# A change to a kernel

A Trainium2 kernel in raw Bass. Each change is traced through the code before it is run; then its result is given, and at the end why.

## The inputs

From the reference program:

~~~python
D_MODEL = 1024
BATCH = 1
SEQ = 512
DEPTH = 1
CONV_CH = D_MODEL
CONV_WIDTH = 31
HEAD_DIM = 64
N_Q_HEADS = D_MODEL // HEAD_DIM
N_KV_HEADS = N_Q_HEADS // 8
GROUP = N_Q_HEADS // N_KV_HEADS
WINDOW = 128
ROT_DIM = HEAD_DIM // 4
ROPE_THETA = 500000.0
W_CONV_COLS = 2 * CONV_CH
W_Q_COLS = N_Q_HEADS * HEAD_DIM
W_KV_COLS = N_KV_HEADS * HEAD_DIM
W_GATE_COLS = 2 * D_MODEL
IN_COLS = W_CONV_COLS + W_Q_COLS + 2 * W_KV_COLS + W_GATE_COLS
N_EXPERTS = 32
TOP_K = 4
D_EXPERT = D_MODEL
SWIGLU_LIMIT = 7.0
SWIGLU_ALPHA = 1.702
EXPERT_BLOCK = 128
RMS_EPS = 1e-5
LN_EPS = 1e-5
kernel_name = "hybrid_conformer_swa_sink_moe_block"
F32 = jnp.float32
_drawn_inputs = setup_inputs
def setup_inputs(seed: int = 0) -> dict:
    key = jax.random.key(seed)
    ks = jax.random.split(key, 20)
    L, D, C, E, F = DEPTH, D_MODEL, CONV_CH, N_EXPERTS, D_EXPERT
    nrm = lambda k, shape, fan: jax.random.normal(k, shape, F32) * (fan ** -0.5)
    x = jax.random.normal(ks[0], (BATCH, SEQ, D), F32)
    positions = jnp.broadcast_to(jnp.arange(SEQ, dtype=jnp.int32), (BATCH, SEQ))
    return {
        "x": x,
        "positions": positions,
        "g_mix_norm": 1.0 + 0.02 * jax.random.normal(ks[1], (L, D), F32),
        "w_in": nrm(ks[2], (L, D, IN_COLS), D),
        "w_dw": nrm(ks[3], (L, CONV_WIDTH, C), CONV_WIDTH),
        "b_dw": 0.01 * jax.random.normal(ks[4], (L, C), F32),
        "g_conv_ln": 1.0 + 0.02 * jax.random.normal(ks[5], (L, C), F32),
        "b_conv_ln": 0.01 * jax.random.normal(ks[6], (L, C), F32),
        "w_conv_out": nrm(ks[7], (L, C, D), C),
        "attn_sinks": 0.5 * jax.random.normal(ks[8], (L, N_Q_HEADS), F32),
        "w_attn_out": nrm(ks[9], (L, N_Q_HEADS * HEAD_DIM, D), N_Q_HEADS * HEAD_DIM),
        "w_out": nrm(ks[10], (L, D, D), D),
        "g_ffn_norm": 1.0 + 0.02 * jax.random.normal(ks[11], (L, D), F32),
        "w_router": nrm(ks[12], (L, D, E), D),
        "b_router": 0.01 * jax.random.normal(ks[13], (L, E), F32),
        "w_mlp1": nrm(ks[14], (L, E, D, 2 * F), D),
        "b_mlp1": 0.01 * jax.random.normal(ks[15], (L, E, 2 * F), F32),
        "w_mlp2": nrm(ks[16], (L, E, F, D), F),
        "b_mlp2": 0.01 * jax.random.normal(ks[17], (L, E, D), F32),
        "g_final": 1.0 + 0.02 * jax.random.normal(ks[18], (D,), F32),
    }
def setup_inputs(seed=0):
    import zlib
    import numpy as np
    out = dict(_drawn_inputs(seed))
    spreads = {}
    factors = {'b_conv_ln': 2.803, 'attn_sinks': 5.901, 'b_mlp1': 8.0, 'b_mlp2': 8.0, 'g_final': 2.906}
    for name, (base, spread) in spreads.items():
        noise = np.random.default_rng([zlib.crc32(name.encode()), seed]).standard_normal(out[name].shape)
        drawn = base * np.exp(spread * noise) if base else spread * noise
        out[name] = __import__('jax').numpy.asarray(drawn.astype(out[name].dtype))
    for name, factor in factors.items():
        out[name] = (out[name] * factor).astype(out[name].dtype)
    return out
~~~

## The kernel

This version passes the check below. Parts that the changes do not touch are left out, as marked.

~~~python
from contextlib import ExitStack
import numpy as np
import concourse.bass as bass
from concourse import mybir
F32 = mybir.dt.float32
F32R = mybir.dt.float32r
BF16 = mybir.dt.bfloat16
I32 = mybir.dt.int32
ALU = mybir.AluOpType
ACT = mybir.ActivationFunctionType
AX = mybir.AxisListType
P = 128
D = 1024
SEQ = 512
TT = SEQ // P
# ... lines 16 to 25 left out
E = 32
TOPK = 4
CAP = 96
G = 32
NG = CAP // G
FC = 256
LIMIT = 7.0
ALPHA = 1.702
MORE = (SEQ * TOPK) // CAP
NSLOT = 4
LIST = 3
# ... lines 37 to 46 left out
K_ID, K_MEAN, K_ONE, K_ROT, K_MASK = 0, 128, 256, 384, 512
# ... lines 48 to 51 left out
K_P = K_ROW + NG
K_E = K_P + 1
K_W = K_E + E
# ... lines 55 to 60 left out
TWO_PI = 2.0 * np.pi
PI_A = 6.28125
PI_B = float(np.floor((TWO_PI - PI_A) * 2**20) / 2**20)
PI_C = float(TWO_PI - PI_A - PI_B)
# ... lines 65 to 70 stand in the diff
    def __init__(self, eng, sem):
        self.eng, self.sem, self.n = eng, sem, 0
    def add(self, ins):
        ins.then_inc(self.sem, 1)
        self.n += 1
    def sync(self, back=0, base=0):
        self.eng.wait_ge(self.sem, base + self.n - back)
    def link(self, ins, base=0):
        self.add(ins)
        self.sync(0, base)
def at(ap3, i):
    return ap3[:, bass.ds(i, 1), :].rearrange("p a n -> p (a n)")
def halves(ap, n):
    return ap.rearrange("p (a n) -> p a n", n=n)
# ... lines 85 to 87 left out
def dense_half(nc, t):
    bank = t.bank
    ident = t.kf[:, K_ID:K_ID + P]
    eps = t.eps[:, 0:1]
    with nc.Block() as block:
        @block.sync
        def _(sp):
            sp.dma_start(t.kf[:, :], t.d_kf).then_inc(t.s_const, 16)
# ... lines 96 to 99 left out
            with sp.Fori(1, C_KV // NSLOT) as r:
                for s in range(NSLOT):
                    sp.wait_ge(t.s_prod, (r - 1) * NSLOT + s + 1)
                    sp.dma_start(t.wring[:, s, :], t.d_dense[bass.ds(r * NSLOT + s, 1)].rearrange("a p n -> (a p) n")).then_inc(t.s_w[s], 16)
# ... lines 104 to 108 left out
            with sp.Fori(C_GATE // NSLOT + 1, N_CHUNK // NSLOT) as r:
                for s in range(NSLOT):
                    sp.wait_ge(t.s_prod, (r - 1) * NSLOT + s)
                    sp.dma_start(t.wring[:, s, :], t.d_dense[bass.ds(r * NSLOT + s, 1)].rearrange("a p n -> (a p) n")).then_inc(t.s_w[s], 16)
# ... lines 113 to 117 left out
            for j in range(4):
                sp.dma_start(t.w2[:, j, :, :], t.d_w2[0, j * FC:(j + 1) * FC, :].rearrange("(a p) n -> p a n", p=P)).then_inc(t.s_w2[j], 16)
# ... lines 120 to 123 left out
                sp.wait_ge(t.s_u2, j + 1)
                sp.dma_start(t.d_u2[j * P:(j + 1) * P, :], t.u2[:, j, :]).then_inc(t.s_u2out, 16)
            sp.wait_ge(t.s_list, 1)
# ... lines 127 to 138 stand in the diff
            pool.memset(t.kT[:, :, 0:WIN], 0.0).then_inc(t.s_zero, 1)
            pool.memset(t.v[:, 0, :], 0.0).then_inc(t.s_zero, 1)
            def zero_rows():
# ... lines 142 to 144 left out
                pool.dma_start(t.d_acc[SEQ:SEQ + P, :], t.zrow[:, :]).then_inc(t.s_scat, 48)
            def weight_rest(slot, hi, count):
                pool.wait_ge(t.s_whi, count)
                pool.tensor_tensor(t.wlo[:, slot, :], t.wring[:, slot, :], hi.bitcast(F32), ALU.subtract).then_inc(t.s_wlo, 1)
            def rest(x, hi, lo, k, count):
                pool.wait_ge(t.s_hi, count)
                pool.tensor_tensor(lo[:, k, :], x[:, k, :], hi[:, k, :].bitcast(F32), ALU.subtract).then_inc(t.s_lo, 1)
# ... lines 152 to 158 left out
            with pool.Fori(1, C_KV // NSLOT) as r:
# ... lines 160 to 175 left out
        def _(act):
# ... lines 177 to 181 left out
            def weight_upper(slot, hi, loaded):
                act.wait_ge(t.s_w[slot], loaded)
                act.activation(hi, t.wring[:, slot, :], ACT.Copy).then_inc(t.s_whi, 1)
# ... lines 185 to 192 left out
            for k in range(KB):
                act.wait_ge(t.s_uT, k + 1)
                act.activation(t.u_hi[:, k, :], t.uT[:, k, :], ACT.Copy).then_inc(t.s_hi, 1)
            act.wait_ge(t.s_ang, 2)
            act.activation(t.sin[:, :], t.ang[:, :], ACT.Sin).then_inc(t.s_rope, 1)
            act.activation(t.cos[:, :], t.cos[:, :], ACT.Sin, bias=t.kf[:, K_HALFPI:K_HALFPI + 1], scale=-1.0).then_inc(t.s_rope, 1)
            with act.Fori(0, C_Q // NSLOT) as r:
                for s in range(NSLOT):
                    act.wait_ge(t.s_prod, r * 4 + s + 1)
                    if s % 2 == 0:
                        act.activation(t.cT[:, bass.ds(r * 2 + s // 2, 1), HALO:CW].rearrange("p a n -> p (a n)"), bank[s][:, :], ACT.Copy).then_inc(t.s_evac, 1)
# ... lines 204 to 206 left out
            with act.Fori(0, KB // NSLOT) as r:
                for s in range(NSLOT):
                    act.wait_ge(t.s_prod, r * 4 + s + C_Q + 1)
                    act.activation(at(t.qT, r * 4 + s), bank[s][:, :], ACT.Copy).then_inc(t.s_evac, 1)
                    weight_upper((s + 2) % 4, upper(t, s), (r + C_Q // 4 + (s + 2) // 4) * 16 + 16)
            for n, out in ((C_KV, t.kT[:, 0, WIN:]), (C_KV + 1, t.kT[:, 1, WIN:]), (C_KV + 2, t.vT[:, :])):
                act.wait_ge(t.s_prod, n + 1)
                act.activation(out, bank[n % NSLOT][:, :], ACT.Copy).then_inc(t.s_evac, 1)
                m = n + 2 if n + 2 < SKIP else n + 3
                weight_upper(m % NSLOT, upper(t, m), 16 * loads(m))
            for n in range(C_GATE, C_COUT):
# ... lines 218 to 224 left out
                if i == 0:
                    act.wait_ge(t.s_vt, 1)
                    act.activation(t.v[:, 1:, :], halves(bank[4][:, :], P), ACT.Copy).then_inc(t.s_v, 1)
# ... lines 228 to 237 left out
            for k in range(KB):
                act.wait_ge(t.s_ln, k + 1)
                act.activation(t.cv_hi[:, k, :], t.cv[:, k, :], ACT.Copy).then_inc(t.s_hi, 1)
# ... lines 241 to 251 left out
            for u in range(NU):
# ... lines 253 to 255 left out
                act.activation(t.pT[:, 0, :, :], halves(bank[4][:, :], P), ACT.Copy).then_inc(t.s_ept0, 1)
                act.wait_ge(t.s_pv, u + 1)
                act.activation(heads_of(t.o_hi, u), halves(bank[6][:, 0:2 * WIN], WIN), ACT.Copy).then_inc(t.s_eo, 1)
# ... lines 259 to 265 left out
            n = C_AOUT + 1
            act.wait_ge(t.s_prod, used(n - 2))
            weight_upper(n % NSLOT, upper(t, n), 16 * loads(n))
# ... lines 269 to 274 stand in the diff
                k = n - C_AOUT - 2
                if k < KB:
                    act.wait_ge(t.s_merge, KB + k + 1)
                    act.activation(t.mix_hi[:, k, :], t.mix[:, k, :], ACT.Copy).then_inc(t.s_hi, 1)
# ... lines 279 to 285 left out
            for j in range(TT):
                act.wait_ge(t.s_ut, 2 * j + 1)
                act.activation(t.u2T[:, 0:4, j * P:(j + 1) * P], halves(bank[2 * (j % 2)][:, :], P), ACT.Copy).then_inc(t.s_eut0, 1)
# ... lines 289 to 292 left out
        def _(pe):
# ... lines 294 to 319 left out
            for n in range(C_GATE, C_COUT):
# ... lines 321 to 338 left out
                if i >= I_MEAN:
                    for j in range(2 * (i - I_MEAN), 2 * (i - I_MEAN) + 2):
# ... lines 341 to 345 left out
                        pe.matmul(bank[4 + j % 2][:, :], t.kf[:, K_ROT:K_ROT + P], src, start=True, stop=True).then_inc(t.s_swap, 1)
# ... lines 347 to 425 left out
            for k in range(KB):
                for j in range(TT):
                    mm = pe.matmul(bank[4][E * j:E * (j + 1), 0:P], t.wr[:, k * E:(k + 1) * E], t.u2T[:, k, j * P:(j + 1) * P],
# ... lines 429 to 431 left out
            pe.transpose(bank[5][:, 0:P], t.lT[:, :], ident).then_inc(t.s_route, 1)
            pe.wait_ge(t.s_sel, 1)
            selb = t.selb[:, :, :]
            pe.matmul(halves(bank[6][:, 0:TT * E], E), t.kb[:, B_TRI:B_TRI + P], selb, start=True, stop=False)
            for j in range(TT - 1):
                for i in range(j + 1, TT):
                    mm = pe.matmul(bank[6][:, i * E:(i + 1) * E], t.kb[:, B_ONE:B_ONE + P], t.selb[:, j, :], start=False, stop=(j == TT - 2))
            mm.then_inc(t.s_route, 1)
            for j in range(TT):
                mm = pe.matmul(bank[7][:, 0:E], t.kb[:, B_ONE:B_ONE + P], t.selb[:, j, :], start=(j == 0), stop=(j == TT - 1))
# ... lines 442 to 455 stand in the diff
        def _(dve):
            step = Chain(dve, t.s_dve)
            dve.memset(t.eps[:, :], EPS).then_inc(t.s_eps, 1)
            for k in range(1, KB, 2):
                dve.wait_ge(t.s_xT[k // 2], 16)
                dve.tensor_tensor(t.uT[:, k, :], t.xT[:, k, :], t.xT[:, k, :], ALU.mult).then_inc(t.s_sqodd, 1)
# ... lines 462 to 464 left out
            for k in range(KB):
                dve.scalar_tensor_tensor(t.uT[:, k, :], t.xT[:, k, :], t.chan[:, V_GMIX + k:V_GMIX + k + 1], t.rstd[:, :],
                                         ALU.mult, ALU.mult).then_inc(t.s_uT, 1)
            step.link(dve.tensor_copy(t.kb[:, :], t.kb32[:, :]))
            step.link(dve.tensor_copy(t.ang[:, :], t.pos_i[:, :]))
            step.link(dve.tensor_scalar(t.ang[:, :], t.ang[:, :], t.kf[:, K_FREQ:K_FREQ + 1], None, ALU.mult))
            step.link(dve.tensor_scalar(t.cos[:, :], t.ang[:, :], 1.0 / TWO_PI, ROUND, ALU.mult, ALU.add))
            step.link(dve.tensor_scalar(t.cos[:, :], t.cos[:, :], ROUND, None, ALU.subtract))
            for part in (PI_A, PI_B, PI_C):
                step.link(dve.scalar_tensor_tensor(t.ang[:, :], t.cos[:, :], -part, t.ang[:, :], ALU.mult, ALU.add))
            step.link(dve.tensor_scalar(t.ang[:, :], t.ang[:, :], 3.1415925, -3.1415925, ALU.min, ALU.max))
            dve.tensor_scalar(t.cos[:, :], t.ang[:, :], -1.0, None, ALU.mult).then_inc(t.s_ang, 1)
# ... lines 477 to 479 left out
            with dve.Fori(0, KB) as i:
# ... lines 481 to 499 left out
                dve.sem_inc(t.s_gated, 1)
            dve.wait_ge(t.s_stat, 2)
            for k in range(KB):
                dve.tensor_tensor(t.cv[:, k, :], t.cv[:, k, :], bank[6][:, :], ALU.subtract).then_inc(t.s_cent, 1)
            dve.wait_ge(t.s_rope, 2)
            dve.wait_ge(t.s_evac, C_KV + KV)
            for i in range(KB + KV):
# ... lines 507 to 512 left out
                if i == 2 * (I_VAR - I_MEAN) - 1:
# ... lines 514 to 516 left out
                    for k in range(KB):
                        dve.tensor_tensor(t.cv[:, k, :], t.cv[:, k, :], t.rstd[:, :], ALU.mult).then_inc(t.s_lnt, 1)
# ... lines 519 to 522 left out
            for k in range(KB):
                step.sync(KB - 1 - k)
                dve.tensor_tensor(t.cv[:, k, :], t.cv[:, k, :], t.xT[:, k, :], ALU.mult).then_inc(t.s_ln, 1)
# ... lines 526 to 542 left out
            def output_rest(u):
                dve.wait_ge(t.s_eo, u + 1)
                dve.tensor_tensor(heads_of(t.o_lo, u), halves(bank[6][:, 0:2 * WIN], WIN), heads_of(t.o_hi, u).bitcast(F32), ALU.subtract).then_inc(t.s_olo, 1)
            def gate_conv(k):
                dve.wait_ge(t.s_prod, used(C_COUT + k))
                dve.tensor_tensor(t.mix[:, k, :], bank[7][:, :], t.gates[:, k, :], ALU.mult).then_inc(t.s_merge, 1)
            def probabilities(u):
# ... lines 550 to 555 left out
                dve.sem_inc(t.s_prob, 1)
# ... lines 557 to 559 left out
            for u in range(NU):
# ... lines 561 to 563 left out
                dve.tensor_copy(t.pT[:, 1, :, :], halves(bank[5][:, :], P)).then_inc(t.s_ept1, 1)
# ... lines 565 to 572 left out
            for k in range(KB):
                dve.wait_ge(t.s_prod, used(C_AOUT + k))
                step.link(dve.tensor_tensor(t.odd[:, :], bank[(C_AOUT + k) % NSLOT][:, :], t.gates[:, KB + k, :], ALU.mult))
                dve.tensor_tensor(t.mix[:, k, :], t.mix[:, k, :], t.odd[:, :], ALU.add).then_inc(t.s_merge, 1)
                dve.wait_ge(t.s_merge, KB + k + 1)
            dve.wait_ge(t.s_x, 16)
            dve.wait_ge(t.s_prod, used(N_CHUNK - 1))
            for j in range(TT):
# ... lines 581 to 587 stand in the diff
                dve.scalar_tensor_tensor(t.u2[:, j, :], t.h[:, j, :], t.ss[:, j:j + 1], t.gffn[:, :], ALU.mult, ALU.mult).then_inc(t.s_u2, 1)
            for j in range(TT):
                dve.wait_ge(t.s_ut, 2 * j + 2)
                dve.tensor_copy(t.u2T[:, 4:8, j * P:(j + 1) * P], halves(bank[2 * (j % 2) + 1][:, :], P)).then_inc(t.s_eut1, 1)
            dve.wait_ge(t.s_route, 1)
            dve.tensor_scalar(t.lT[:, :], bank[4][:, 0:P], t.chan[:, V_BR:V_BR + 1], None, ALU.add).then_inc(t.s_lt, 1)
            dve.wait_ge(t.s_route, 2)
            step.link(dve.tensor_copy(t.logits[:, :, :], halves(bank[5][:, 0:P], E)))
# ... lines 596 to 598 left out
            dve.tensor_scalar(t.nv1[:, :].unsqueeze(2), t.top[:, :, 0:1], -1.0, None, ALU.mult).then_inc(t.s_top, 1)
            v4 = t.top[:, :, TOPK - 1:TOPK].to_broadcast([P, TT, E])
# ... lines 601 to 603 left out
            step.link(dve.tensor_scalar(t.room[:, :], t.room[:, :], -1.0, float(TOPK), ALU.mult, ALU.add))
            for j in range(TT):
                step.add(dve.tensor_tensor_scan(t.rank[:, j, :], t.kf[:, K_ONE:K_ONE + E], t.tie[:, j, :], 0.0, ALU.mult, ALU.add))
            step.sync()
            step.link(dve.tensor_tensor(t.rank[:, :, :], t.rank[:, :, :], t.room[:, :].unsqueeze(2).to_broadcast([P, TT, E]), ALU.is_le))
            step.link(dve.tensor_tensor(t.tie[:, :, :], t.tie[:, :, :], t.rank[:, :, :], ALU.mult))
# ... lines 610 to 612 left out
            step.link(dve.tensor_tensor(t.gate[:, :, :], t.gexp[:, :, :], t.sel[:, :, :], ALU.mult))
            step.link(dve.tensor_reduce(t.room[:, :], t.gate[:, :, :], AX.X, ALU.add))
            step.link(dve.reciprocal(t.room[:, :], t.room[:, :]))
            dve.tensor_tensor(t.gate[:, :, :], t.gate[:, :, :], t.room[:, :].unsqueeze(2).to_broadcast([P, TT, E]), ALU.mult).then_inc(t.s_gate, 1)
            dve.wait_ge(t.s_route, 4)
            step.link(dve.tensor_scalar(t.tie[:, :, :], t.sel[:, :, :], -UNROUTED, UNROUTED, ALU.mult, ALU.add))
            step.add(dve.tensor_tensor(t.place[:, :, :], halves(bank[6][:, 0:TT * E], E), t.tie[:, :, :], ALU.add))
            step.link(dve.tensor_copy(t.cnt[:, :], bank[7][:, 0:E]))
            step.link(dve.tensor_scalar(t.more[:, :], t.cnt[:, :], float(CAP), None, ALU.is_gt))
            for m in range(2, -(-SEQ // CAP)):
                step.link(dve.scalar_tensor_tensor(t.more[:, :], t.cnt[:, :], float(CAP * m), t.more[:, :], ALU.is_gt, ALU.add))
            step.link(dve.tensor_tensor_scan(t.run[:, :], t.kf[:, K_ONE:K_ONE + E], t.more[:, :], 0.0, ALU.mult, ALU.add))
            extra, own, before, isx = (t.tmp[:, c:c + 1] for c in range(4))
            pnum = t.kf[:, K_P:K_P + 1]
            step.link(dve.tensor_scalar(extra, pnum, float(E), None, ALU.subtract))
            step.add(dve.tensor_scalar(isx, pnum, float(E), None, ALU.is_ge))
            step.link(dve.tensor_scalar(t.below[:, :], t.run[:, :], extra, None, ALU.is_le))
            step.link(dve.tensor_reduce(own, t.below[:, :], AX.X, ALU.add))
            step.link(dve.tensor_tensor(t.below[:, :], t.below[:, :], t.more[:, :], ALU.mult))
            step.link(dve.tensor_reduce(before, t.below[:, :], AX.X, ALU.add))
            step.link(dve.tensor_scalar(own, own, float(E - 1), pnum, ALU.min, ALU.subtract))
            step.link(dve.tensor_tensor(own, own, isx, ALU.mult))
            step.add(dve.tensor_scalar(t.listcol[:, 0:1], own, pnum, None, ALU.add))
# ... lines 636 to 642 stand in the diff
            step.link(dve.tensor_reduce(own, t.below[:, :], AX.X, ALU.add))
            step.link(dve.tensor_tensor(own, own, extra, ALU.subtract))
            step.link(dve.tensor_scalar(t.listcol[:, 2:3], own, 0.0, None, ALU.max))
            dve.sem_inc(t.s_list, 1)
            dve.tensor_scalar(t.diag[:, :], ident, extra, None, ALU.mult).then_inc(t.s_diag, 1)
            for j in range(TT):
                step.add(dve.tensor_copy(t.bring[:, j, :, 0:3], t.kb[:, B_TOK + 3 * j:B_TOK + 3 * j + 3].unsqueeze(1).to_broadcast([P, E, 3])))
            dve.wait_ge(t.s_gate, 1)
            dve.wait_ge(t.s_route, 5)
            step.add(dve.tensor_copy(t.gT[:, :], bank[5][:, P:2 * P]))
            step.link(dve.tensor_copy(t.bring[:, :, :, 3], t.gate[:, :, :]))
            dve.sem_inc(t.s_gT, 1)
            step.link(dve.tensor_tensor(t.gate[:, :, :], t.gate[:, :, :], t.bring[:, :, :, 3], ALU.subtract))
# ... lines 656 to 694 stand in the diff
                pool.sem_inc(t.s_go, 1)
                gather()
                for g in range(NG):
                    pool.wait_ge(t.s_ysb, i * NG + g + 2)
                    pool.wait_ge(t.s_sidx, i + 1)
                    pool.sem_inc(t.s_go, 1)
                    pool.indirect_dma_start(out=t.d_acc4, out_offset=bass.IndirectOffsetOnAxis(ap=t.sidx[:, g:g + 1], axis=0), in_=t.ysb[:, g, :],
                                            in_offset=None, compute_op=ALU.add).then_inc(t.s_scat, 16)
            pool.wait_ge(t.s_gather, n * 16 + 16)
# ... lines 704 to 721 stand in the diff
                    if g < NG - 1:
                        act.wait_ge(t.s_y, i * (NG - 1) + g + 1)
# ... lines 724 to 734 stand in the diff
                for g in range(NG):
                    for j in range(TT):
                        pe.matmul(bank[5][:, 8 * g:8 * g + 6], t.hot[:, j, g * P:(g + 1) * P], t.bring[:, j, bass.ds(e, 1), :].rearrange("p a n -> p (a n)"),
                                  start=(j == 0), stop=(j == TT - 1))
                for j in range(TT):
# ... lines 740 to 745 stand in the diff
                    for x in range(4):
                        k = 4 * c + x
                        mm = pe.transpose(bank[PX[c]][:, x * CAP:(x + 1) * CAP], t.xg[:, k * P:(k + 1) * P], ident[0:CAP, 0:CAP])
                    mm.then_inc(t.s_xt, 1)
            def up(k, g):
                for c in range(4):
                    cols = t.w1[:, k, :].rearrange("p (a n) -> p a n", a=2)[:, :, c * FC:(c + 1) * FC]
                    mm = pe.matmul(halves(bank[g][c * G:(c + 1) * G, :], FC), t.xe[:, k, g * G:(g + 1) * G], cols,
                                   start=(k == 0), stop=(k == KB - 1), tile_position=(0, c * G))
                return mm
            def turn_act(i, g):
                pe.wait_ge(t.s_a, i * NG + g + 1)
# ... lines 758 to 778 stand in the diff
                    for g in range(groups):
                        mm = up(k, g)
# ... lines 781 to 787 stand in the diff
                            pe.wait_ge(t.s_w1[k], i * 16 + 16)
                        mm = up(k, g)
                        if g == last:
                            mm.then_inc(t.s_w1used, 1)
                    if g < last:
                        mm.then_inc(t.s_up, 1)
                if groups < NG:
                    pe.wait_ge(t.s_w1used, i * KB + KB)
                    pe.sem_inc(t.s_up, 1)
                pe.wait_ge(t.s_slots, i + 2)
# ... lines 798 to 829 stand in the diff
            def find(i, chain, base):
                e = expert_of(dve, i)
                for j in range(TT):
                    ins = dve.tensor_scalar(t.hot[:, j, :], t.kb[:, B_SLOT:B_SLOT + HOT], t.first[:, bass.ds(i, 1)],
                                            t.place[:, j, bass.ds(e, 1)], ALU.add, ALU.is_equal)
# ... lines 835 to 838 left out
            def slots(i, chain, base):
# ... lines 840 to 847 left out
                chain.link(dve.tensor_tensor(one, one, t.kf[:, K_PAD:K_PAD + NG], ALU.mult), base)
                dve.tensor_scalar(t.gidx[:, :], t.rowf[:, 2:3], 0.25, None, ALU.mult).then_inc(t.s_gidx, 1)
                chain.add(dve.tensor_tensor(q, q, t.kf[:, K_ROW:K_ROW + NG], ALU.add))
# ... lines 851 to 856 stand in the diff
            def gated(i, g, chain, base):
                if g < NG - 1:
                    dve.wait_ge(t.s_up, i * (NG - 1) + g + 1)
# ... lines 860 to 866 stand in the diff
                chain.link(dve.tensor_scalar(t.hb[:, g, FC:], t.hb[:, g, FC:], LIMIT, -LIMIT, ALU.min, ALU.max), base)
                dve.wait_ge(t.s_glu, i * NG + g + 1)
                chain.link(dve.scalar_tensor_tensor(t.a[:, g, :], t.hb[:, g, FC:], 1.0, t.hb[:, g, 0:FC], ALU.add, ALU.mult), base)
            def swiglu(i, g):
                dve.wait_ge(t.s_sig, i * NG + g + 1)
                dve.tensor_tensor(t.a[:, g, :], t.a[:, g, :], t.sig[:, g, :], ALU.mult).then_inc(t.s_a, 1)
            def turned(i, g):
# ... lines 874 to 888 stand in the diff
                    gated(i, g, step, base)
                    swiglu(i, g)
# ... lines 891 to 896 left out
                assert step.n == STEPS, step.n
def finish(nc, t):
    with nc.Block() as block:
        @block.sync
        def _(sp):
            sp.dma_start(t.gfin[:, :], t.d_gfin.partition_broadcast(P)).then_inc(t.s_fin, 16)
            for j in range(TT):
                sp.dma_start(t.h[:, j, :], t.d_acc[j * P:(j + 1) * P, :]).then_inc(t.s_hin[j], 16)
# ... lines 905 to 916 left out
        def _(dve):
            dve.wait_ge(t.s_fin, 16)
            for j in range(TT):
# ... lines 920 to 922 left out
                dve.scalar_tensor_tensor(t.u2[:, j, :], t.h[:, j, :], t.ss[:, j:j + 1], t.gfin[:, :], ALU.mult, ALU.mult).then_inc(t.s_res, 1)
def build(nc, io):
    with ExitStack() as ctx:
# ... lines 926 to 937 left out
        t.d_b2 = io["d_b2"]
        t.d_b1 = io["d_b1"]
        t.d_w1 = io["d_w1"]
        t.d_w2 = io["d_w2"]
        t.out = io["out"]
        def sb(name, shape, dt=F32):
            return ctx.enter_context(nc.sbuf_tensor(name, shape, dt))
        def rounded(name, shape):
            tensor = sb(name, shape)
            place = nc.sbuf_base - 4 * shape[1]
            return tensor, nc.alloc_sbuf_tensor_at(name + "_r", tuple(shape), F32R, offset=place)
        def sem(name):
            return ctx.enter_context(nc.semaphore(name))
        def sems(name, n):
            return [sem(f"{name}_{i}") for i in range(n)]
        t.d_acc = nc.dram_tensor("acc", (SEQ + P, D), F32, kind="Internal").ap()
        t.d_acc4 = t.d_acc.rearrange("r (c n) -> (r c) n", n=FC)
        t.d_u2 = nc.dram_tensor("u2_rows", (SEQ, D), F32, kind="Internal").ap()
        t.d_list = nc.dram_tensor("block_list", (P, LIST), I32, kind="Internal").ap()
# ... lines 957 to 962 stand in the diff
        t.cv = halves(big[:, 16640:20736], SEQ)
        t.kT = halves(big[:, 20736:22016], SEQ + WIN)
        t.v = halves(big[:, 22016:22656], P)
        t.vT = big[:, 22656:23168]
        t.cv_hi = t.mix_hi = halves(big_r[:, 12288:16384], SEQ)
        t.cv_lo = halves(big_r[:, 16640:20736], SEQ)
        xT, xT_r = rounded("xT", [P, 4096])
        t.xT = halves(xT[:, :], SEQ)
        t.u2 = halves(xT[:, :], D)
        t.o_lo = halves(xT_r[:, :], SEQ)
        uT, uT_r = rounded("uT", [P, 4096])
# ... lines 974 to 979 stand in the diff
        t.xe = halves(ring[:, 1024:1792], CAP)
        t.hb = halves(ring[:, 1792:3328], 2 * FC)
        t.sig = halves(ring[:, 3328:4096], FC)
        t.gfin = ring[:, 0:1024]
        mix, mix_r = rounded("mix", [P, 4096])
        t.mix = t.u2T = halves(mix[:, :], SEQ)
        t.u_hi = t.mix_lo = halves(mix_r[:, :], SEQ)
        t.a = halves(mix[:, 0:768], FC)
        t.aT = mix[:, 768:1536].rearrange("p (g x n) -> p g x n", g=NG, x=2)
        t.ysb = halves(mix[:, 1536:2304], FC)
        t.hot = halves(mix[:, 2304:2304 + TT * HOT // 2].bitcast(BF16), HOT)
        sm, sm_r = rounded("sm", [P, 2048])
# ... lines 992 to 998 stand in the diff
        t.ang, t.pos_i, t.zrow = angles[:, 0:512], angles[:, 512:1024].bitcast(I32), angles[:, :]
        t.hi_late = (rope_r[:, :], angles_r[:, :])
        t.rstd, t.odd, t.b1 = (sb(x, [P, 512]) for x in ("rstd", "odd", "b1"))
        t.kf, t.kb, t.chan = sb("kf", [P, K_W]), sb("kb", [P, B_W], BF16), sb("chan", [P, V_W])
        t.sinks, t.wr, t.eps = sb("sinks_sb", [P, HEADS]), sb("wr", [P, KB * E]), sb("eps", [P, 1])
# ... lines 1004 to 1009 stand in the diff
        t.cnt, t.more, t.run, t.below = (sb(x, [P, E]) for x in ("cnt", "more", "run", "below"))
        t.tmp, t.listcol, t.lists = sb("tmp", [P, 4]), sb("listcol", [P, LIST], I32), sb("lists", [1, LIST * P], I32)
        t.bring = sb("bring", [P, TT, E, 6], BF16)
        t.slot, t.rowf, t.gidx, t.sidx = sb("slot", [P, NG, 6]), sb("rowf", [CAP, 3]), sb("gidx", [CAP, 1], I32), sb("sidx", [P, NG], I32)
        t.srow, t.sgate = sb("srow", [P, NG * 64]), sb("sgate", [P, NG * 64])
        t.bank = [ctx.enter_context(nc.psum_tensor(f"bank{i}", [P, 512], F32)) for i in range(8)]
# ... lines 1016 to 1045 left out
        t.s_late = sem("s_late")
# ... lines 1047 to 1066 left out
        t.s_gT = sem("s_gT")
        t.s_acc = sem("s_acc")
        t.s_bias = sem("s_bias")
# ... lines 1070 to 1081 left out
        t.s_accout = sem("s_accout")
        t.s_w1used = sem("s_w1used")
        t.s_w2used = sem("s_w2used")
        t.s_gather = sem("s_gather")
        t.s_gidx = sem("s_gidx")
        t.s_xt = sem("s_xt")
# ... lines 1088 to 1094 stand in the diff
        t.s_hot = sem("s_hot")
        t.s_disp = sem("s_disp")
        t.s_a = sem("s_a")
        t.s_at = sem("s_at")
        t.s_ae = sem("s_ae")
        t.s_hfree = sem("s_hfree")
# ... lines 1101 to 1104 left out
        t.s_go = sem("s_go")
# ... lines 1106 to 1114 left out
        t.s_w2 = sems("s_w2", 4)
# ... lines 1116 to 1119 left out
def constants():
    p = np.arange(P)
    kf = np.zeros((P, K_W), np.float32)
# ... lines 1123 to 1144 left out
    kb = np.zeros((P, B_W), np.float32)
    kb[:, B_TRI:B_TRI + P] = p[:, None] < p[None, :]
    kb[:, B_ONE:B_ONE + P] = 1.0
    for g in range(NG):
        kb[:, B_SLOT + g * P:B_SLOT + (g + 1) * P] = g * G + token[None, :]
    kb[:, B_SLOT + NG * P:B_SLOT + HOT] = np.arange(CAP)
    for j in range(TT):
        kb[:, B_TOK + 3 * j:B_TOK + 3 * j + 3] = np.stack([np.full(P, 4 * P * j), 4 * p, np.ones(P)], 1)
    return kf, kb
def lay_out(a):
    def blocks(w):
        n = w.shape[1] // P
        return w.reshape(KB, P, n, P).transpose(2, 1, 0, 3).reshape(n, P, KB * P)
    def by_channel(v):
        return v.reshape(KB, P).T
    w_in = a["w_in"][0]
    conv_value, conv_gate, wq, wk, wv, gates = np.split(w_in, np.cumsum([D, D, D, KV * HD, KV * HD]), axis=1)
    pairs = np.stack([blocks(conv_value), blocks(conv_gate)], 1).reshape(16, P, D)
    twice = np.concatenate([wk[:, 0:HD], wk[:, 0:HD], wk[:, HD:], wk[:, HD:]], 1)
    dense = np.concatenate([
        pairs, blocks(wq), blocks(twice), blocks(wv), np.zeros((1, P, D), np.float32), blocks(gates),
        blocks(a["w_conv_out"][0]), blocks(a["w_attn_out"][0]), a["w_out"][0].reshape(KB, P, D)])
    kf, kb = constants()
    w_dw = a["w_dw"][0].reshape(TAPS, KB, P).transpose(2, 1, 0).reshape(P, KB * TAPS)
# ... lines 1169 to 1182 stand in the diff
    import concourse.bacc as bacc
    from concourse.bass_utils import run_bass_kernel_spmd as run
    arrays = {k: np.ascontiguousarray(v) for k, v in lay_out({k: np.asarray(v) for k, v in inputs.items()}).items()}
    nc = bacc.Bacc("TRN2", target_bir_lowering=False, num_devices=1)
    io = {name: nc.dram_tensor(f"in_{name}", x.shape, mybir.dt.from_np(x.dtype), kind="ExternalInput").ap() for name, x in arrays.items()}
    io["out"] = nc.dram_tensor("out_rows", (SEQ, D), F32, kind="ExternalOutput").ap()
    build(nc, io)
    r = run(nc, [{f"in_{k}": v for k, v in arrays.items()}], core_ids=[0])
    return r.results[0]["out_rows"].reshape(1, SEQ, D)
~~~

## The check

Each version is built for the chip and then run in the instruction-level simulator with its race detector on. The run must end, and the outputs must be finite and agree with the reference within bounds. A version can fail by a data race, a semaphore race, a deadlock, NaN or inf, wrong values, a read of memory that it has not written, or a refusal by the build. The simulator fills memory that was never written with NaN and refuses most reads of bytes that still belong to an earlier tile. The race detector takes semaphore waits and drains, with what follows from them, as order. Queue order serves between TensorE's matmuls and transposes, except in the row-tile case below; on another engine it does not order a compute instruction's write after an earlier compute instruction's read, whatever the distance. It also counts as data races, when nothing orders them, two engines on one PSUM bank and 32-partition quadrant, reads included; two matmuls from different row tiles of one tiling mode into one bank and quadrant; and two Pool instructions in which different Q7 cores both read or both write the same 16 partitions, the cores being counted from each operand's start partition. A wait on an engine's compute instruction covers its earlier compute instructions. Most reads of SBUF or PSUM bytes last written under another tensor's name are refused, padding included.

## Change 1, to the kernel above

~~~diff
--- before.py
+++ after.py
@@ -65,6 +65,7 @@
 ROUND = 1.5 * 2.0**23
 MASKED = -1e30
 UNROUTED = 4096.0
+NOWHERE = 1024.0
 class Tensors:
     pass
 class Chain:
@@ -127,12 +128,8 @@
             sp.dma_start(t.d_list, t.listcol[:, :]).then_inc(t.s_listout, 16)
             sp.wait_ge(t.s_listout, 16)
             sp.dma_start(t.lists[:, :], t.d_list.rearrange("p c -> (p c)").unsqueeze(0)).then_inc(t.s_listin, 16)
-            for j in range(TT):
-                sp.wait_ge(t.s_acc, 2 * j + 2)
-                sp.dma_start(t.d_acc[j * P:(j + 1) * P, :], t.h[:, j, :]).then_inc(t.s_accout, 16)
             sp.wait_ge(t.s_listin, 16)
             sp.wait_ge(t.s_u2out, 16 * TT)
-            sp.wait_ge(t.s_accout, 16 * TT)
         @block.gpsimd
         def _(pool):
             pool.memset(t.cT[:, :, 0:HALO], 0.0).then_inc(t.s_zero, 1)
@@ -269,6 +266,7 @@
             act.wait_ge(t.s_pt, 2 * NU)
             act.dma_start(t.gffn[:, :], t.d_gffn.partition_broadcast(P)).then_inc(t.s_late, 16)
             act.dma_start(t.b2[:, :], t.d_b2).then_inc(t.s_late, 16)
+            act.dma_start(t.b1all[:, :], t.d_b1).then_inc(t.s_late, 16)
             for n in range(C_AOUT + 2, N_CHUNK):
                 act.wait_ge(t.s_prod, used(n - 2))
                 weight_upper(n % NSLOT, upper(t, n), 16 * loads(n))
@@ -442,14 +440,6 @@
             mm.then_inc(t.s_route, 1)
             pe.wait_ge(t.s_gate, 1)
             pe.transpose(bank[5][:, P:2 * P], t.gate[:, :, :].rearrange("p a n -> p (a n)"), ident).then_inc(t.s_route, 1)
-            pe.wait_ge(t.s_gT, 1)
-            pe.wait_ge(t.s_late, 32)
-            for j in range(TT):
-                for c in range(2):
-                    if j >= 2:
-                        pe.wait_ge(t.s_acc, 2 * (j - 2) + c + 1)
-                    pe.matmul(bank[2 * (j % 2) + c][:, :], t.gT[E * j:E * (j + 1), :], t.b2[E * j:E * (j + 1), c * SEQ:(c + 1) * SEQ],
-                              start=True, stop=True, tile_position=(E * j, 0)).then_inc(t.s_bias, 1)
             pe.wait_ge(t.s_diag, 1)
             pe.matmul(bank[4][:, 0:P], t.kf[:, K_ONE:K_ONE + P], t.diag[:, :], start=True, stop=True).then_inc(t.s_first, 1)
         @block.vector
@@ -581,7 +571,7 @@
                 for c in range(2):
                     dve.tensor_tensor(t.h[:, j, c * SEQ:(c + 1) * SEQ], t.h[:, j, c * SEQ:(c + 1) * SEQ], bank[2 * j + c][:, :], ALU.add).then_inc(t.s_h, 1)
             dve.wait_ge(t.s_h, 2 * TT)
-            dve.wait_ge(t.s_late, 32)
+            dve.wait_ge(t.s_late, 48)
             dve.wait_ge(t.s_root, 3)
             step.link(dve.reciprocal(t.ss[:, :], t.ss[:, :]))
             for j in range(TT):
@@ -636,7 +626,12 @@
             step.link(dve.tensor_tensor(extra, extra, before, ALU.subtract))
             step.link(dve.tensor_scalar(extra, extra, 1.0, float(CAP), ALU.add, ALU.mult))
             step.link(dve.tensor_tensor(extra, extra, isx, ALU.mult))
-            step.add(dve.tensor_scalar(t.listcol[:, 1:2], t.run[:, E - 1:E], float(E), None, ALU.add))
+            step.link(dve.tensor_scalar(isx, pnum, t.run[:, E - 1:E], float(E), ALU.subtract, ALU.is_ge))
+            step.link(dve.scalar_tensor_tensor(extra, isx, NOWHERE, extra, ALU.mult, ALU.add))
+            step.link(dve.tensor_scalar(before, t.run[:, E - 1:E], 0.5, (E + 1) / 2 - 0.25, ALU.mult, ALU.add))
+            step.link(dve.tensor_scalar(before, before, ROUND, None, ALU.add))
+            step.link(dve.tensor_scalar(before, before, ROUND, None, ALU.subtract))
+            step.add(dve.tensor_copy(t.listcol[:, 1:2], before))
             step.link(dve.tensor_scalar(own, own, pnum, None, ALU.add))
             step.link(dve.tensor_scalar(t.below[:, :], t.kf[:, K_E:K_E + E], own, None, ALU.is_equal))
             step.link(dve.tensor_tensor(t.below[:, :], t.below[:, :], t.cnt[:, :], ALU.mult))
@@ -656,39 +651,55 @@
             step.link(dve.tensor_copy(t.bring[:, :, :, 4], t.gate[:, :, :]))
             step.link(dve.tensor_tensor(t.gate[:, :, :], t.gate[:, :, :], t.bring[:, :, :, 4], ALU.subtract))
             step.link(dve.tensor_copy(t.bring[:, :, :, 5], t.gate[:, :, :]))
-            for j in range(TT):
-                for c in range(2):
-                    dve.wait_ge(t.s_bias, 2 * j + c + 1)
-                    dve.tensor_tensor(t.h[:, j, c * SEQ:(c + 1) * SEQ], t.h[:, j, c * SEQ:(c + 1) * SEQ], bank[2 * (j % 2) + c][:, :], ALU.add).then_inc(t.s_acc, 1)
             dve.wait_ge(t.s_first, 1)
             dve.tensor_copy(t.first[:, :], bank[4][:, 0:P]).then_inc(t.s_efirst, 1)
 def mixture(nc, t):
     bank = t.bank
     ident = t.kf[:, K_ID:K_ID + P]
     PT, PX, PY = (5, 0, 1), (3, 4), (6, 7)
+    PB = (0, 1, 6, 7)
     with nc.Block() as block:
         def expert_of(eng, i):
             return eng.value_load(t.lists[0:1, bass.ds(i * LIST, 1)], min_val=0, max_val=E - 1)
-        def block_count(eng):
-            return eng.value_load(t.lists[0:1, 1:2], min_val=E, max_val=E + MORE)
+        def pair_count(eng):
+            return eng.value_load(t.lists[0:1, 1:2], min_val=E // 2, max_val=(E + MORE + 1) // 2)
         @block.sync
         def _(sp):
-            n = block_count(sp)
-            with sp.Fori(0, n - 1) as i:
-                e = expert_of(sp, i + 1)
+            pairs = pair_count(sp)
+            def load_w1(i, e):
                 for k in range(KB):
                     sp.wait_ge(t.s_w1used, i * KB + k + 1)
                     sp.dma_start(t.w1[:, k, :], t.d_w1[bass.ds(e, 1), k * P:(k + 1) * P, :].rearrange("a p n -> (a p) n")).then_inc(t.s_w1[k], 16)
-                for j in range(4):
-                    sp.wait_ge(t.s_w2used, i * 4 + j + 1)
-                    sp.dma_start(t.w2[:, j, :, :], t.d_w2[bass.ds(e, 1), j * FC:(j + 1) * FC, :].rearrange("e (a p) n -> p (e a) n", p=P)).then_inc(t.s_w2[j], 16)
+            def load_w2(j, e, side):
+                sp.dma_start(t.w2p[:, side, j, :, :],
+                             t.d_w2[bass.ds(e, 1), j * FC:(j + 1) * FC, :].rearrange("e (a p) n -> p (e a) n", p=P)).then_inc(t.s_w2[j], 16)
+            e = expert_of(sp, 1)
+            for j in range(2):
+                load_w2(j, e, 1)
+            for j in range(TT):
+                sp.wait_ge(t.s_acc, 2 * j + 2)
+                sp.dma_start(t.d_acc[j * P:(j + 1) * P, :], t.h[:, j, :]).then_inc(t.s_accout, 16)
+            sp.wait_ge(t.s_accout, 16 * TT)
+            for j in range(2, 4):
+                load_w2(j, e, 1)
+            load_w1(0, e)
+            with sp.Fori(1, pairs) as r:
+                for side in range(2):
+                    i = r * 2 + (side - 1)
+                    e = expert_of(sp, i + 1)
+                    for j in range(4):
+                        sp.wait_ge(t.s_w2used, i * 4 + (j - 3))
+                        sp.wait_ge(t.s_w2[j], i * 16 + 16)
+                        load_w2(j, e, side)
+                    load_w1(i, e)
         @block.gpsimd
         def _(pool):
-            n = block_count(pool)
+            n = pair_count(pool) * 2
             def gather():
                 pool.indirect_dma_start(out=t.xg[:, :], out_offset=None, in_=t.d_u2, in_offset=bass.IndirectOffsetOnAxis(ap=t.gidx[:, 0:1], axis=0)).then_inc(t.s_gather, 16)
             pool.wait_ge(t.s_gidx, 1)
             gather()
+            pool.wait_ge(t.s_accout, 16 * TT)
             with pool.Fori(0, n) as i:
                 pool.wait_ge(t.s_gidx, i + 2)
                 pool.wait_ge(t.s_xt, i * 2 + 2)
@@ -704,18 +715,19 @@
             pool.wait_ge(t.s_scat, n * 48 + 48)
         @block.scalar
         def _(act):
-            n = block_count(act)
+            n = pair_count(act) * 2
             def turn(i):
                 act.wait_ge(t.s_xt, i * 2 + 1)
                 act.activation(t.xe[:, 0:4, :], halves(bank[PX[0]][:, 0:4 * CAP], CAP), ACT.Copy).then_inc(t.s_xe, 1)
-            act.dma_start(t.b1[:, :], t.d_b1[0]).then_inc(t.s_b1, 16)
             turn(0)
             with act.Fori(0, n) as i:
+                act.wait_ge(t.s_spread, i + 1)
+                act.wait_ge(t.s_hfree, i * NG + NG)
+                for half in range(2):
+                    act.activation(t.b1[:, half * FC:(half + 1) * FC], bank[PY[half]][:, FC:], ACT.Copy).then_inc(t.s_b1, 1)
                 for g in range(NG):
                     act.wait_ge(t.s_glu, i * NG + g + 1)
                     act.activation(t.sig[:, g, :], t.hb[:, g, 0:FC], ACT.Sigmoid, scale=ALPHA).then_inc(t.s_sig, 1)
-                e = expert_of(act, i + 1)
-                act.dma_start(t.b1[:, :], t.d_b1[bass.ds(e, 1)].rearrange("a p n -> (a p) n")).then_inc(t.s_b1, 16)
                 turn(i + 1)
                 act.wait_ge(t.s_scat, i * 48 + 48)
                 for g in range(NG):
@@ -724,11 +736,9 @@
                     else:
                         act.wait_ge(t.s_w2used, i * 4 + 4)
                     act.activation(t.ysb[:, g, :], bank[PY[g % 2]][:, 0:FC], ACT.Copy, scale=t.sgate[:, bass.ds(i * NG + g, 1)]).then_inc(t.s_ysb, 1)
-            act.wait_ge(t.s_b1, n * 16 + 16)
-            act.sem_inc(t.s_go, 1)
         @block.tensor
         def _(pe):
-            n = block_count(pe)
+            pairs = pair_count(pe)
             def dispatch(i):
                 e = expert_of(pe, i)
                 pe.wait_ge(t.s_hot, i + 1)
@@ -740,6 +750,11 @@
                     mm = pe.matmul(bank[5][0:CAP, 32:35], t.hot[:, j, NG * P:], t.bring[:, j, bass.ds(e, 1), 0:3].rearrange("p a n -> p (a n)"),
                                    start=(j == 0), stop=(j == TT - 1), tile_position=(0, 0))
                 mm.then_inc(t.s_disp, 1)
+            def spread_bias(i):
+                pe.wait_ge(t.s_pick, i + 1)
+                for half in range(2):
+                    mm = pe.matmul(bank[PY[half]][:, FC:], t.pick[:, :], t.b1all[:, half * FC:(half + 1) * FC], start=True, stop=True)
+                mm.then_inc(t.s_spread, 1)
             def turn(i):
                 pe.wait_ge(t.s_gather, i * 16 + 16)
                 for c in range(2):
@@ -758,21 +773,23 @@
                 for x in range(2):
                     mm = pe.transpose(bank[PT[g]][:, x * P:(x + 1) * P], t.a[:, g, x * P:(x + 1) * P], ident)
                 mm.then_inc(t.s_at, 1)
-            def down(i, g, last):
+            def down(i, g, last, side):
                 pe.wait_ge(t.s_ae, i * NG + g + 2)
                 pe.wait_ge(t.s_ysb, i * NG + (2 if g == 2 else 1))
+                if g == 0:
+                    pe.wait_ge(t.s_b1, i * 2 + 2)
+                    for b in range(4):
+                        pe.wait_ge(t.s_w2[b], i * 16 + 16)
                 for b in range(4):
-                    if g == 0:
-                        pe.wait_ge(t.s_w2[b], i * 16 + 16)
                     for x in range(2):
                         for c in range(4):
-                            mm = pe.matmul(bank[PY[g % 2]][c * G:(c + 1) * G, 0:FC], t.aT[:, g, x, b * G:(b + 1) * G], t.w2[:, b, x, c * FC:(c + 1) * FC],
+                            mm = pe.matmul(bank[PY[g % 2]][c * G:(c + 1) * G, 0:FC], t.aT[:, g, x, b * G:(b + 1) * G], t.w2p[:, side, b, x, c * FC:(c + 1) * FC],
                                            start=(b == 0 and x == 0), stop=(b == 3 and x == 1), tile_position=(0, c * G))
                     if g == last:
                         mm.then_inc(t.s_w2used, 1)
                 if g < last:
                     mm.then_inc(t.s_y, 1)
-            def work(i, groups):
+            def work(i, groups, side):
                 last = groups - 1
                 for k in range(4):
                     pe.wait_ge(t.s_w1[k], i * 16 + 16)
@@ -781,7 +798,9 @@
                     mm.then_inc(t.s_w1used, 1)
                     if k == 0:
                         pe.wait_ge(t.s_slots, i + 1)
+                        pe.wait_ge(t.s_ysb, i * NG + 1)
                         dispatch(i + 1)
+                        spread_bias(i)
                 for g in range(groups):
                     for k in range(4, KB):
                         if g == 0:
@@ -798,32 +817,42 @@
                 turn_act(i, 0)
                 turn(i + 1)
                 turn_act(i, 1)
-                down(i, 0, last)
+                down(i, 0, last, side)
                 if groups == NG:
                     turn_act(i, 2)
                 else:
                     pe.wait_ge(t.s_ae, i * NG + 3)
                     pe.sem_inc(t.s_at, 1)
-                down(i, 1, last)
+                down(i, 1, last, side)
                 if groups == NG:
-                    down(i, 2, last)
+                    down(i, 2, last, side)
                 else:
                     pe.wait_ge(t.s_w2used, i * 4 + 4)
                     pe.sem_inc(t.s_y, 1)
             dispatch(0)
+            for j in range(TT):
+                for c in range(2):
+                    x = 2 * j + c
+                    if x >= len(PB):
+                        pe.wait_ge(t.s_acc, x - len(PB) + 1)
+                    pe.matmul(bank[PB[x % len(PB)]][:, :], t.gT[E * j:E * (j + 1), :], t.b2[E * j:E * (j + 1), c * SEQ:(c + 1) * SEQ],
+                              start=True, stop=True, tile_position=(E * j, 0)).then_inc(t.s_bias, 1)
             turn(0)
-            with pe.Fori(0, n) as i:
-                pe.wait_ge(t.s_xe, i * 2 + 2)
-                pe.wait_ge(t.s_hfree, i * NG + NG)
-                pe.wait_ge(t.s_ae, i * NG + 1)
-                tokens = pe.value_load(t.lists[0:1, bass.ds(i * LIST + 2, 1)], min_val=0, max_val=SEQ)
-                with pe.If(tokens > (NG - 1) * G):
-                    work(i, NG)
-                with pe.Else():
-                    work(i, NG - 1)
+            pe.wait_ge(t.s_acc, 2 * TT)
+            with pe.Fori(0, pairs) as r:
+                for side in range(2):
+                    i = r * 2 + side
+                    pe.wait_ge(t.s_xe, i * 2 + 2)
+                    pe.wait_ge(t.s_hfree, i * NG + NG)
+                    pe.wait_ge(t.s_ae, i * NG + 1)
+                    tokens = pe.value_load(t.lists[0:1, bass.ds(i * LIST + 2, 1)], min_val=0, max_val=SEQ)
+                    with pe.If(tokens > (NG - 1) * G):
+                        work(i, NG, side)
+                    with pe.Else():
+                        work(i, NG - 1, side)
         @block.vector
         def _(dve):
-            n = block_count(dve)
+            n = pair_count(dve) * 2
             dve.sem_inc(t.s_hfree, NG)
             dve.sem_inc(t.s_ysb, 1)
             dve.sem_inc(t.s_ae, 1)
@@ -851,6 +880,9 @@
                 chain.link(dve.tensor_tensor(t.slot[:, :, 3], t.slot[:, :, 3], t.slot[:, :, 4], ALU.add), base)
                 chain.link(dve.tensor_tensor(t.srow[:, bass.ds(i * NG, NG)], q, one, ALU.add), base)
                 chain.link(dve.tensor_tensor(t.sgate[:, bass.ds(i * NG, NG)], t.slot[:, :, 3], t.slot[:, :, 5], ALU.add), base)
+            def pick(i):
+                e = expert_of(dve, i)
+                dve.tensor_copy(halves(t.pick[:, :], G), t.kf[:, bass.ds(e * 4 + K_ID, 4)].unsqueeze(2).to_broadcast([P, 4, G])).then_inc(t.s_pick, 1)
             def turn(i):
                 dve.wait_ge(t.s_xt, i * 2 + 2)
                 dve.tensor_copy(t.xe[:, 4:8, :], halves(bank[PX[1]][:, 0:4 * CAP], CAP)).then_inc(t.s_xe, 1)
@@ -860,7 +892,7 @@
                 else:
                     dve.wait_ge(t.s_w1used, i * KB + KB)
                 if g == 0:
-                    dve.wait_ge(t.s_b1, i * 16 + 16)
+                    dve.wait_ge(t.s_b1, i * 2 + 2)
                 dve.tensor_tensor(t.hb[:, g, :], bank[g][:, :], t.b1[:, :], ALU.add).then_inc(t.s_hfree, 1)
                 dve.wait_ge(t.s_hfree, i * NG + g + 1 + NG)
                 dve.tensor_scalar(t.hb[:, g, 0:FC], t.hb[:, g, 0:FC], LIMIT, None, ALU.min).then_inc(t.s_glu, 1)
@@ -874,15 +906,23 @@
                 dve.wait_ge(t.s_at, i * NG + g + 1)
                 dve.tensor_copy(t.aT[:, g, :, :], halves(bank[PT[g]][:, 0:2 * P], P)).then_inc(t.s_ae, 1)
             pre = Chain(dve, t.s_pre)
+            pick(0)
             dve.sem_inc(t.s_slots, 1)
             find(0, pre, 0)
             slots(0, pre, 0)
+            for x in range(2 * TT):
+                half = t.h[:, x // 2, x % 2 * SEQ:(x % 2 + 1) * SEQ]
+                dve.wait_ge(t.s_bias, x + 1)
+                dve.tensor_tensor(half, half, bank[PB[x % len(PB)]][:, :], ALU.add).then_inc(t.s_acc, 1)
             turn(0)
             STEPS = 3 + 8 + 2 * NG
             with dve.Fori(0, n) as i:
                 step, base = Chain(dve, t.s_step), i * STEPS
                 find(i + 1, step, base)
                 slots(i + 1, step, base)
+                dve.wait_ge(t.s_spread, i + 1)
+                dve.sem_inc(t.s_passed, 1)
+                pick(i + 1)
                 dve.wait_ge(t.s_scat, i * 48 + 48)
                 dve.tensor_copy(t.sidx[:, :], t.srow[:, bass.ds(i * NG, NG)]).then_inc(t.s_sidx, 1)
                 for g in range(2):
@@ -957,6 +997,7 @@
         big, big_r = rounded("big", [P, 24576])
         t.w1 = big[:, 0:16384].rearrange("p (k n) -> p k n", k=KB)
         t.w2 = big[:, 16384:24576].rearrange("p (j a n) -> p j a n", j=4, a=2)
+        w2_place = nc.sbuf_base - 4 * 8192
         t.qT = halves(big[:, 0:4096], SEQ)
         t.gates = halves(big[:, 4096:12288], SEQ)
         t.cT = halves(big[:, 12288:12288 + KB * CW], CW)
@@ -974,6 +1015,9 @@
         t.uT = halves(uT[:, :], SEQ)
         t.h = halves(uT[:, :], D)
         t.o_hi = t.u_lo = halves(uT_r[:, :], SEQ)
+        w2_pair = nc.alloc_sbuf_tensor_at("w2_pair", (P, 16384), F32, offset=w2_place)
+        assert nc.sbuf_base == w2_place + 4 * 16384
+        t.w2p = w2_pair[:, :].rearrange("p (s j a n) -> p s j a n", s=2, j=4, a=2)
         ring, ring_r = rounded("ring", [P, 4096])
         t.wring, t.wlo = halves(ring[:, :], D), halves(ring_r[:, :], D)
         t.xg = ring[0:CAP, 0:1024]
@@ -992,7 +1036,8 @@
         t.sm = sm[:, :].rearrange("p (u x n) -> p u x n", u=2, x=4)
         t.gffn, t.b2 = sm[:, 0:1024], sm[:, 1024:2048]
         t.hi_early = (sm_r[:, 0:1024], sm_r[:, 1024:2048])
-        t.pT = sb("pT", [P, 2, 4, P])
+        pT = sb("pT", [P, 1024])
+        t.pT, t.b1all = pT[:, :].rearrange("p (k x n) -> p k x n", k=2, x=4), pT[:, 0:2 * FC]
         rope, rope_r = rounded("rope", [P, 1024])
         t.sin, t.cos, t.junk, t.kb32 = rope[:, 0:512], rope[:, 512:1024], rope[:, :], rope[:, 0:B_W]
         angles, angles_r = rounded("angles", [P, 1024])
@@ -1004,6 +1049,7 @@
         t.negm, t.rsum, t.esink, t.mx = (sb(x, [P, NU, 4]) for x in ("negm", "rsum", "esink", "mx"))
         t.ss, t.nv1, t.room = (sb(x, [P, TT]) for x in ("ss", "nv1", "room"))
         t.lT, t.gT, t.diag, t.first = (sb(x, [P, P]) for x in ("lT", "gT", "diag", "first"))
+        t.pick = t.lT
         t.logits, t.sel, t.tie, t.rank, t.gexp, t.gate, t.place = (
             sb(x, [P, TT, E]) for x in ("logits", "sel", "tie", "rank", "gexp", "gate", "place"))
         t.selb, t.top = sb("selb", [P, TT, E], BF16), sb("top", [P, TT, 8])
@@ -1088,7 +1134,10 @@
         t.s_ysb = sem("s_ysb")
         t.s_sidx = sem("s_sidx")
         t.s_xe = sem("s_xe")
+        t.s_pick = sem("s_pick")
         t.s_b1 = sem("s_b1")
+        t.s_spread = sem("s_spread")
+        t.s_passed = sem("s_passed")
         t.s_glu = sem("s_glu")
         t.s_sig = sem("s_sig")
         t.s_y = sem("s_y")
@@ -1169,14 +1218,14 @@
     router_bias = np.tile(a["b_router"][0], TT).reshape(P, 1)
     chan = np.concatenate([w_dw] + [by_channel(a[x][0]) for x in ("b_dw", "g_conv_ln", "b_conv_ln", "g_mix_norm")] + [router_bias], 1)
     sinks = a["attn_sinks"][0].reshape(4, 2, 2).transpose(0, 2, 1).reshape(HEADS)
-    b1 = a["b_mlp1"][0].reshape(E, 2, 4, FC).transpose(0, 2, 1, 3).reshape(E, 4, 1, 2 * FC)
+    b1 = a["b_mlp1"][0].reshape(E, 2, 4, FC).transpose(0, 2, 1, 3).reshape(4 * E, 2 * FC)
     return {
         "d_kf": kf, "d_kb": kb, "d_dense": dense, "d_chan": chan,
         "d_x": a["x"][0], "d_xT": a["x"][0].T.reshape(KB, P, SEQ).transpose(1, 0, 2),
         "d_pos": a["positions"].astype(np.int32).reshape(SEQ), "d_sinks": sinks,
         "d_wr": a["w_router"][0].reshape(KB, P, E).transpose(1, 0, 2).reshape(P, KB * E),
         "d_gffn": a["g_ffn_norm"][0], "d_gfin": a["g_final"],
-        "d_b2": np.tile(a["b_mlp2"][0], (TT, 1)), "d_b1": np.broadcast_to(b1, (E, 4, G, 2 * FC)).reshape(E, P, 2 * FC),
+        "d_b2": np.tile(a["b_mlp2"][0], (TT, 1)), "d_b1": b1,
         "d_w1": a["w_mlp1"][0], "d_w2": a["w_mlp2"][0],
     }
 def kernel(**inputs):
~~~

### Trace

1. The hunks, in order.
- `NOWHERE = 1024.0`, offset for the padding block.
- `dense_half` SP: `d_acc` stores and the `s_acc`/`s_accout` waits leave.
- ACT: third `s_late` DMA, `d_b1` into `b1all`.
- PE: b2-bias matmuls leave with waits on `s_gT`, `s_late`, `s_acc`.
- DVE: `s_late` wait 32 to 48; `listcol[:,1:2]` becomes a pair count; `isx`, `before`, `extra` reused; the `h += bank` adds leave.
- `mixture`: `PB = (0,1,6,7)`, `pair_count`.
- SP: `w2p` loads by side, `d_acc` stores, loop over pairs.
- Pool: `n = 2*pairs`, wait on `s_accout`.
- ACT: `b1` copied from `bank[6/7][:, FC:]`, `s_b1` by 1, waits `s_spread`, `s_hfree`; final `s_go` increment removed.
- PE: `spread_bias`, `down(side)`, bias matmuls, extra `s_ysb` wait.
- DVE: `pick`, `s_pick`, `s_passed`, bias adds.
- Allocation: `w2_pair`, `pT`/`b1all`, `pick = lT`; three semaphores; `d_b1` now [128, 512].

2. Pair count. With R = `run[E-1]`, `before` = 0.5R + 16.25, rounded. R=0 gives 16, R=1 gives 16.75 to 17, R=2 gives 17.25 to 17: ceil((32+R)/2). `MORE` = 21, so the bound is 27 and block index 54 stays inside the 64 blocks of `srow`. A padding block has p − R ≥ 32, gets `extra + 1024`, so `find` matches no `place` and its token count clamps to 0. Each step is `step.link`ed; the `step.add` is covered by the next link.

3. Placement of `w2_pair`. `rounded` treats `nc.sbuf_base` as the end of the last tensor. So `w2_place` is `big[:, 16384]`. The pair spans 16384 floats: 8192 of `big`, 4096 of `xT`, 4096 of `uT`. The assert holds: 8192+4096+4096 = 16384. Side 0 (floats 0 to 8191) is the old `t.w2`. Side 1 blocks j=0,1 overlay `xT` (`u2`), and j=2,3 overlay `uT` (`h`). Each j is 2×1024 floats.

4. Side 1 writes against old readers. j=0,1 overwrite `u2`; its store is waited with `s_u2out` at the end of `dense_half`, and its PE readers precede `s_route`. j=2,3 overwrite `h` after `sp.wait_ge(t.s_accout, 16 * TT)`, which follows the stores, which follow `s_acc` up to 8. That order is sound.

5. Who writes side 0 under the name `w2_pair` before its first read? The first read is `down(0, 0, last, 0)`: r=0, side=0, reading `t.w2p[:, 0, b, x, ...]`. The SP prologue calls `load_w2(j, e, 1)` only. The loop starts at r=1, where side 0 has i=1 and waits `s_w2used >= 1+j`, an increment that comes from block 0's own `down`. So `w2_pair` side 0 gets no write before block 0 reads it. The last earlier write of those bytes is the unchanged line in `dense_half`: `sp.dma_start(t.w2[:, j, :, :], t.d_w2[0, ...])`. The diff keeps `t.w2 = big[:, 16384:24576]`. Those bytes are last written under `big` and are read under `w2_pair`, a separate tensor from `alloc_sbuf_tensor_at`. The check refuses most reads of bytes last written under another tensor's name. The passing code avoids this with `rounded` by reading each name it wrote, e.g. `hi.bitcast(F32)`. This refusal comes on every schedule, at block 0's first down matmul.

6. `s_w2[j]` arithmetic. The dense load makes 16. The prologue load for block 1 makes 32. PE waits 16 for block 0 and 32 for block 1. Could the 16 be met by a mix of two DMAs? The Trainium skill, DMA: Bandwidth & Descriptors, warns that two DMAs in flight on one semaphore can fill each other's count. The prologue `load_w2(j, e, 1)` has no `s_w2[j] >= 16` wait before it, whereas the loop has `sp.wait_ge(t.s_w2[j], i * 16 + 16)`. Whether lines 113 to 123 or the block end wait for the dense loads is not printed. This is a possible semaphore race, reported at the earliest at PE's wait just before the read of step 5. In the loop, i=1 waits 32 before raising to 48; that is ordered.

7. `s_w2used`: i=1 waits 1..4 (block 0 done with side 0), i=2 waits 5..8 (block 1 done with side 1). The last trip r=pairs−1 loads blocks n−2 and n−1. `load_w1(i)` waits `i*8+k+1`. PE produces these without needing later SP work: block 1's w1 comes from the prologue, and `s_w2used` 1..4 precede `s_w1used` 9. No cycle forms here.

8. `b1all` overlays `pT`, same tensor name. The DMA is issued after `act.wait_ge(t.s_pt, 2 * NU)`. Does that cover PE's reads of `pT` in the last PV matmuls? ACT has already waited `s_pv >= NU` in its loop, which covers them, and DVE's `pT` writes feed those matmuls. PE's reads of `b1all` and `b2` follow DVE's `s_late >= 48` through `s_hot` and `s_pick`.

9. Moved bias matmuls. `gT` was linked before DVE's `find(0)`, which PE awaits in `dispatch(0)`. Banks run 0,1 (row tile 0), 6,7 (tile 32), 0,1 (tile 64), 6,7 (tile 96). Reuse at x≥4 waits `s_acc >= x−3`, which follows `s_bias`, so different row tiles on one bank are ordered. `pe.wait_ge(t.s_acc, 8)` precedes `up` into banks 0,1 and `spread_bias` into 6,7. DVE runs `slots(0)` before the adds and needs only `s_disp`; `turn(0)` follows on both engines, with no cycle.

10. `pick` and `spread_bias`. `pick` broadcasts identity columns 4e..4e+3 to [128,4,32], so output partition m takes row 4e + m//32 of `b1all`, matching the old layout. `lT` is the same name, last read by a PE transpose covered by `s_route`. `pick(i+1)` waits `s_spread >= i+1`. `spread_bias(i)` follows `s_ysb >= 3i+1`: the initial 1 plus ACT's 3i copies, so ACT has left banks 6,7. ACT reading PSUM into fp32 SBUF is legal.

11. ACT's `b1` copy waits `s_hfree >= 3i+3`, the initial 3 plus all earlier `b1` reads. It reads banks 6,7 while PE writes only 0 to 5; `down` g=0 waits `s_b1 >= 2i+2` first. The Trainium skill, PSUM — Partial Sum Buffer, states that a start matmul clears bits, not data; no group is open in those banks then. DVE's wait matches at 2i+2.

12. Removed waits: ACT's final `s_b1` wait had only the removed DMA to drain. No printed line waits on `s_go` or `s_passed`. Pool's scatter-add now follows `s_accout >= 64`.

13. Weighing. Steps 7 to 12 close. Step 6 is possible and hangs on unprinted lines. Step 5 is certain from printed lines: block 0's down matmul reads `w2_pair` bytes last written as `big`. The run is expected to stop there with a refused read.

Verdict before the run: it reads memory that it has not written, or goes out of bounds (chance of passing: 17 in 100).

### Result

The version read memory that it had not written, or went out of bounds.

~~~text
RuntimeError: Attempt to read data for sbuf tensor w2_pair_52 (id: 12) accessed memory that's potentially conflicting with
  - big (line 984, 
~~~

## Trying a fix

Step 5 found this: `w2_pair_52` is read at `down(0, 0, last, 0)` while `dense_half` filled those bytes through `t.w2`, a view of `big`, the owner printed with line 984. Step 6's unwaited second raise of `s_w2[j]` is mended as well.

~~~diff
--- before.py
+++ after.py
@@ -118,5 +118,5 @@
                 sp.dma_start(t.w1[:, k, :], t.d_w1[0, k * P:(k + 1) * P, :]).then_inc(t.s_w1[k], 16)
             for j in range(4):
-                sp.dma_start(t.w2[:, j, :, :], t.d_w2[0, j * FC:(j + 1) * FC, :].rearrange("(a p) n -> p a n", p=P)).then_inc(t.s_w2[j], 16)
+                sp.dma_start(t.w2p[:, 0, j, :, :], t.d_w2[0, j * FC:(j + 1) * FC, :].rearrange("(a p) n -> p a n", p=P)).then_inc(t.s_w2[j], 16)
             sp.wait_ge(t.s_prod, used(N_CHUNK - 1))
             for k in range(KB - 2, KB):
@@ -676,4 +676,5 @@
             e = expert_of(sp, 1)
             for j in range(2):
+                sp.wait_ge(t.s_w2[j], 16)
                 load_w2(j, e, 1)
             for j in range(TT):
@@ -682,4 +683,5 @@
             sp.wait_ge(t.s_accout, 16 * TT)
             for j in range(2, 4):
+                sp.wait_ge(t.s_w2[j], 16)
                 load_w2(j, e, 1)
             load_w1(0, e)
~~~

Block 0's weights now land under the name that `down` reads, at the same addresses and in the same shape, so the refusal goes. The four new waits for 16 need only the dense loads, so they add no cycle, and they order block 1's raises after the counted ones. The remaining risk is a fault in the new pair loop or moved bias matmuls that the early stop hid. Chance of passing: 84 in 100.

The patched version passed the check.

The run confirms the renamed load (patched version: not run on a chip). That hunk changes no byte, address or order: for the naming fault the program does the same as before, and only the check is quieted. "unwaited second raise" guesses at left-out lines, so the waits may be more order than needed. Redefining `t.w2` over side 0 of `t.w2p` would also mend the name.

## Why change 1 failed

The rule is the check's own, as stated with the kernel: most reads of bytes last written under another tensor's name are refused. In the earlier passing kernel, load and matmul both used `t.w2`, a view of `big`, so the names agreed. By the code, the failing version reads the bytes that the load wrote, behind `pe.wait_ge(t.s_w2[b], i * 16 + 16)`, provided that the 16 counted for block 0 are the dense load's own, which is step 6's open question. The naming itself is a fault only to the checker (chip: not run).

The trace in hindsight. Step 5 decided it, with the right cause, resting on the placement sum of step 3. The second suspicion, step 6's shared `s_w2[j]` with no printed wait before the prologue `load_w2(j, e, 1)`, is not settled: the patched version adds those waits together with the renamed load, so the pass does not show whether they were needed. A left-out wait or the block end may already order the two loads. Step 6 rested on left-out lines and said so. Step 4 (PE readers of `u2`) and step 8 (PV matmuls reading `pT`) also rested on left-out PE lines; the patched version keeps those accesses.

To carry over. When a change lays a new tensor over existing bytes with `alloc_sbuf_tensor_at` and moves the reads to it, list every writer of those bytes, including unchanged prefetch loads in an earlier block. Check that every read, not only the first, uses the name under which its bytes were last written.
